# A change to a kernel

A Trainium2 kernel in Tile. Each change is traced through the code before it is run; then its result is given, and at the end why.

## The inputs

From the reference program:

~~~python
D_MODEL = 1024
BATCH = 1
SEQ = 1024
DEPTH = 1
D_MIX = D_MODEL
POOL_WIDTH = D_MIX // 4
POOL_WINDOWS = (2, 4, 8, 16)
N_POOL_GROUPS = len(POOL_WINDOWS)
POOL_GROUP_DIM = POOL_WIDTH // N_POOL_GROUPS
SSD_WIDTH = D_MIX - POOL_WIDTH
SSD_HEAD_DIM = 64
SSD_HEADS = SSD_WIDTH // SSD_HEAD_DIM
SSD_GROUPS = 4
SSD_HEADS_PER_GROUP = SSD_HEADS // SSD_GROUPS
SSD_STATE = 128
SSD_CONV = 4
SSD_CHUNK = 128
SSD_CONV_DIM = SSD_WIDTH + 2 * SSD_GROUPS * SSD_STATE
IN_PROJ_DIM = POOL_WIDTH + SSD_WIDTH + SSD_CONV_DIM + SSD_HEADS
N_EXPERT_GROUPS = 4
EXPERTS_PER_GROUP = 8
N_EXPERTS = N_EXPERT_GROUPS * EXPERTS_PER_GROUP
TOP_K = 2
EXPERT_FF = 512
MOE_BLOCK = 128
NORM_EPS = 1e-6
kernel_name = "hymba_pool_ssd_hmoe_adaln"
_drawn_inputs = setup_inputs
def setup_inputs(seed: int = 0) -> dict:
    key = jax.random.key(seed)
    ks = jax.random.split(key, 24)
    f32 = jnp.float32
    nrm = lambda k, shape, scale: jax.random.normal(k, shape, f32) * scale
    x = jax.random.normal(ks[0], (BATCH, SEQ, D_MODEL), f32)
    c = jax.random.normal(ks[1], (BATCH, D_MODEL), f32)
    w_ada = nrm(ks[2], (DEPTH, D_MODEL, 6 * D_MODEL), D_MODEL ** -0.5)
    b_ada = nrm(ks[3], (DEPTH, 6 * D_MODEL), 0.02)
    w_in = nrm(ks[4], (DEPTH, D_MODEL, IN_PROJ_DIM), D_MODEL ** -0.5)
    w_pool = nrm(ks[5], (DEPTH, N_POOL_GROUPS, POOL_GROUP_DIM, POOL_GROUP_DIM), POOL_GROUP_DIM ** -0.5)
    pool_scale = 1.0 + nrm(ks[6], (DEPTH, POOL_WIDTH), 0.1)
    conv_w = nrm(ks[7], (DEPTH, SSD_CONV, SSD_CONV_DIM), SSD_CONV ** -0.5)
    conv_b = nrm(ks[8], (DEPTH, SSD_CONV_DIM), 0.02)
    dt0 = jnp.exp(jax.random.uniform(ks[9], (DEPTH, SSD_HEADS), f32, np.log(1e-3), np.log(1e-1)))
    dt_bias = dt0 + jnp.log(-jnp.expm1(-dt0))
    a_log = jnp.log(jax.random.uniform(ks[10], (DEPTH, SSD_HEADS), f32, 1.0, 16.0))
    d_skip = 1.0 + nrm(ks[11], (DEPTH, SSD_HEADS), 0.1)
    ssd_norm_w = 1.0 + nrm(ks[12], (DEPTH, SSD_WIDTH), 0.1)
    w_out = nrm(ks[13], (DEPTH, D_MIX, D_MODEL), D_MIX ** -0.5)
    w_group = nrm(ks[14], (DEPTH, D_MODEL, N_EXPERT_GROUPS), D_MODEL ** -0.5)
    b_group = nrm(ks[15], (DEPTH, N_EXPERT_GROUPS), 0.01)
    w_router = nrm(ks[16], (DEPTH, D_MODEL, N_EXPERTS), D_MODEL ** -0.5)
    b_router = nrm(ks[17], (DEPTH, N_EXPERTS), 0.01)
    w13 = nrm(ks[18], (DEPTH, N_EXPERTS, D_MODEL, 2 * EXPERT_FF), D_MODEL ** -0.5)
    w2 = nrm(ks[19], (DEPTH, N_EXPERTS, EXPERT_FF, D_MODEL), EXPERT_FF ** -0.5)
    final_norm_w = 1.0 + nrm(ks[20], (D_MODEL,), 0.1)
    return {"x": x, "c": c, "w_ada": w_ada, "b_ada": b_ada, "w_in": w_in,
            "w_pool": w_pool, "pool_scale": pool_scale, "conv_w": conv_w, "conv_b": conv_b,
            "dt_bias": dt_bias, "a_log": a_log, "d_skip": d_skip, "ssd_norm_w": ssd_norm_w,
            "w_out": w_out, "w_group": w_group, "b_group": b_group, "w_router": w_router,
            "b_router": b_router, "w13": w13, "w2": w2, "final_norm_w": final_norm_w}
def setup_inputs(seed=0):
    import zlib
    import numpy as np
    out = dict(_drawn_inputs(seed))
    spreads = {}
    factors = {'conv_b': 2.933, 'b_group': 96.375, 'b_router': 5.777, 'd_skip': 2.763}
    for name, (base, spread) in spreads.items():
        noise = np.random.default_rng([zlib.crc32(name.encode()), seed]).standard_normal(out[name].shape)
        drawn = base * np.exp(spread * noise) if base else spread * noise
        out[name] = __import__('jax').numpy.asarray(drawn.astype(out[name].dtype))
    for name, factor in factors.items():
        out[name] = (out[name] * factor).astype(out[name].dtype)
    return out
~~~

## The kernel

This version passes the check below. Parts that the changes do not touch are left out, as marked.

~~~python
from contextlib import ExitStack
import concourse.bass as bass
import concourse.tile as tile
from concourse import mybir
from concourse.masks import make_identity
from concourse._compat import with_exitstack
F32 = mybir.dt.float32
F16 = mybir.dt.float16
I32 = mybir.dt.int32
AF = mybir.ActivationFunctionType
ALU = mybir.AluOpType
AX = mybir.AxisListType
PSUM = bass.MemoryType.PSUM
DRAM = bass.MemoryType.DRAM
T = 1024
D = 1024
NT = 8
H = 12
WS = 256.0
HS = 16.0
INV = 1.0 / (WS * HS)
EPS = 1e-6
NE = 32
SENT = 1024
UNROLL = 8
LEAF = 2
NRAW = 16
ROUTE = {3: (0, 4), 6: (4, 3), 7: (7, 1)}
ROUTE_B = {(5, 5): 0}
Q = 4
# ... lines 31 to 39 stand in the diff
                 w_router, b_router, w13, w2, final_norm_w, out, dbg=None):
    nc = tc.nc
    V, A, G, PE, SP = nc.vector, nc.scalar, nc.gpsimd, nc.tensor, nc.sync
    def dump(name, ap):
        if dbg and name in dbg:
# ... lines 45 to 53 stand in the diff
        for _ in range(3):
            V.tensor_tensor(tmp, y, y, op=ALU.mult)
            V.scalar_tensor_tensor(tmp, tmp, -0.5, v, op0=ALU.mult, op1=ALU.mult)
            V.scalar_tensor_tensor(y, tmp, 1.5, y, op0=ALU.add, op1=ALU.mult)
    dram = ctx.enter_context(tc.tile_pool(name="dram", bufs=1, space=DRAM))
    const = ctx.enter_context(tc.tile_pool(name="const", bufs=1))
    h2tab = dram.tile([2 * T + 128, 512], F32, name="h2tab")
    acc = dram.tile([2 * T + 128, 512], F32, name="acc")
# ... lines 62 to 67 stand in the diff
        A.dma_start(vecs[r0:r0 + src.shape[0]], src)
    identf = const.tile([128, 128], F32, name="identf")
    make_identity(nc, identf)
    identh = const.tile([128, 128], F16, name="identh")
    V.tensor_copy(identh, identf)
    onesf = const.tile([128, 128], F32, name="onesf")
    V.memset(onesf, 1.0)
    onesh = const.tile([128, 128], F16, name="onesh")
    V.memset(onesh, 1.0)
# ... lines 77 to 87 stand in the diff
    V.memset(wp, 0.0)
    for g in range(4):
        p0 = 64 * (g % 2)
        later.append((wp[p0:p0 + 64, g // 2, p0:p0 + 64], w_pool[g]))
    invw = const.tile([128, 2], F32, name="invw")
    cnt16 = const.tile([128, 2, 16], F32, name="cnt16")
    G.iota(cnt16, pattern=[[0, 2], [1, 16]], base=1, channel_multiplier=0,
           allow_small_or_imprecise_dtypes=True)
    for g, w in enumerate((2, 4, 8, 16)):
        p0 = 64 * (g % 2)
        V.memset(invw[p0:p0 + 64, g // 2:g // 2 + 1], 1.0 / w)
        V.tensor_scalar(cnt16[p0:p0 + 64, g // 2, :], cnt16[p0:p0 + 64, g // 2, :], float(w), None, op0=ALU.min)
    rc16 = const.tile([128, 2, 16], F32, name="rc16")
    V.reciprocal(rc16, cnt16)
    wr = const.tile([128, 8, 36], F32, name="wr")
    later.append((wr[:, :, 0:4], w_group.rearrange("(k p) n -> p k n", p=128)))
    later.append((wr[:, :, 4:36], w_router.rearrange("(k p) n -> p k n", p=128)))
    dsc = const.tile([128, NE], F32, name="dsc")
    G.iota(dsc, pattern=[[1, NE]], base=0, channel_multiplier=0, allow_small_or_imprecise_dtypes=True)
    pref = const.tile([128, 8], F32, name="pref")
    G.iota(pref, pattern=[[-1, 8]], base=8, channel_multiplier=0, allow_small_or_imprecise_dtypes=True)
    tokp = const.tile([128, NT], F32, name="tokp")
    G.iota(tokp, pattern=[[128, NT]], base=0, channel_multiplier=1, allow_small_or_imprecise_dtypes=True)
    halfc = const.tile([128, 1], F32, name="halfc")
    V.memset(halfc[0:64], 0.0)
    V.memset(halfc[64:128], 1.0)
# ... lines 114 to 120 stand in the diff
    scT = const.tile([128, 8], F32, name="scT")
    g2h = const.tile([128, 512], F32, name="g2h")
    adc = const.tile([128, 3, 2], F32, name="adc")
    V.memset(adc, 0.0)
    V.memset(adc[:, 1:3, 0:1], 1.0)
    V.memset(adc[0:64, 1, 0:1], INV)
    V.memset(adc[0:64, 2, 1:2], 1.0)
    dtt = const.tile([128, NT, H], F32, name="dtt")
    acs = const.tile([128, NT, H], F32, name="acs")
# ... lines 130 to 136 stand in the diff
    yps = [ypool.tile([128, T], F32, name=f"yps{j}") for j in range(2)]
    ypl = [t.bitcast(F16).rearrange("p (a n) -> p a n", a=2) for t in yps]
    st_w = ExitStack()
    st_b = ExitStack()
    hpool = st_b.enter_context(tc.tile_pool(name="hpool", bufs=1))
    hT = [hpool.tile([128, 2, T], F16, name=f"hT{k}") for k in range(8)]
    win = st_b.enter_context(tc.tile_pool(name="win", bufs=3))
    st_m = ExitStack()
# ... lines 145 to 150 stand in the diff
    man = tc.manual_schedule(engines=MANUAL0)
    man.__enter__()
    MORD = [6, 10, 0, 1, 7, 11, 2, "u1", 8, 12, 3, 4, 9, 13, 5, "u0"]
    mw, zw = [], []
    def load_m(now=True):
        if len(mw) == len(MORD):
            return
        m = MORD[len(mw)]
        c0 = 128 * int(m[1]) if isinstance(m, str) else 1024 + 128 * m
        r = win.tile([128, 8, 128], F32, name="win")
        SP.dma_start(r, w_in[:, c0:c0 + 128].rearrange("(k p) n -> p k n", p=128))
        t = whl.tile([128, 2, 8, 128], F16, name="whl")
# ... lines 163 to 169 stand in the diff
            return
        ts = []
        for h in range(2):
            r = win.tile([128, 4, 192], F32, name="win")
            SP.dma_start(r, w_in[h * 512:(h + 1) * 512, 256 + 192 * g:448 + 192 * g].rearrange("(k p) n -> p k n", p=128))
            t = wzl.tile([128, 2, 4, 192], F16, name="wz")
            split(t[:, 0], t[:, 1], r)
            ts.append(t)
        zw.append(ts)
    def ada_step(s, k, po, pool, tag):
        for h in range(2):
            t = pool.tile([128, D], F32, name=tag)
            SP.dma_start(t, w_ada[k * 128:(k + 1) * 128, (2 * s + h) * D:(2 * s + h + 1) * D])
            for j in (2 * h, 2 * h + 1):
                mm(po[32 * j:32 * j + 1, :], cs[:, k:k + 1], t[:, (j % 2) * 512:(j % 2) * 512 + 512], k == 0, k == 7)
    def ada_begin(s):
        brow = adp.tile([128, 512], F32, name="brow")
        V.memset(brow, 0.0)
        for j in range(4):
            SP.dma_start(brow[32 * j:32 * j + 1, :], b_ada[4 * s + j:4 * s + j + 1])
        po = bank("zp")
        V.memset(po, 0.0)
        return brow, po
    def ada_end(brow, po):
# ... lines 194 to 210 stand in the diff
    ss = pa.tile([128, NT], F32, name="ss")
    rs = pa.tile([128, NT], F32, name="rs")
    rt = pa.tile([128, NT], F32, name="rt")
# ... lines 214 to 239 stand in the diff
        av = pa.tile([128, 2, 2], F32, name="av", bufs=2)
        V.tensor_reduce(av, pc[:, 0:256].rearrange("p (b s e r) -> p s b e r", b=2, s=2, e=2)[:, :, :, :, 0], axis=AX.X, op=ALU.add)
# ... lines 242 to 359 stand in the diff
    pm = st_m.enter_context(tc.tile_pool(name="pm", bufs=1, side="right"))
    xtok = pb.tile([128, NT, 768], F32, name="xtok")
    gss = pb.tile([128, 4, NT], F32, name="gss")
    grs = pb.tile([128, 4, NT], F32, name="grs")
    grt = pb.tile([128, 4, NT], F32, name="grt")
    ev = {}
# ... lines 366 to 379 stand in the diff
            PE.transpose(pt[:, i * 128:(i + 1) * 128], t[:, (4 * q + i) * 128:(4 * q + i + 1) * 128], identf)
        A.activation(xtok[:, 4 * q:4 * q + 4, j * 128:(j + 1) * 128], pt.rearrange("p (c n) -> p c n", c=4), AF.Copy)
    def pool_tile(j, ps):
        u = pm.tile([128, T], F32, name="uT", bufs=1)
        A.activation(u, ps, AF.Copy, scale=INV)
        src, w = u, 1
        for step in range(2 * j + 2):
            dst = pm.tile([128, T], F32, name="xT", bufs=2)
            last = step == 2 * j + 1
            p0 = 64 if last else 0
            V.tensor_tensor(dst[p0:, w:], src[p0:, w:], src[p0:, :T - w], op=ALU.add)
            V.tensor_copy(dst[p0:, 0:w], src[p0:, 0:w])
            if last:
                V.tensor_copy(dst[0:64], src[0:64])
            src, w = dst, 2 * w
        h16 = pm.tile([128, 16], F32, name="h16", bufs=2)
        V.tensor_tensor(h16, src[:, 0:16], rc16[:, j, :], op=ALU.mult)
        V.tensor_tensor(src[:, 0:16], h16, u[:, 0:16], op=ALU.subtract)
        V.scalar_tensor_tensor(src[:, 16:], src[:, 16:], invw[:, j:j + 1], u[:, 16:], op0=ALU.mult, op1=ALU.subtract)
        for h in range(2):
            after(5 + h, pool_mm, j, src, h)
    def pool_mm(j, src, h):
        pt = bank("ab")
        mm(pt, wp[:, j, :], src[:, 512 * h:512 * h + 512], True, True)
        split(ypl[j][:, 0, 512 * h:512 * h + 512], ypl[j][:, 1, 512 * h:512 * h + 512], pt, HS)
    def finish(i, ps):
        m = MORD[i]
# ... lines 407 to 431 stand in the diff
        ps = bank("zp")
        for k in range(8):
            for n, (a, b) in enumerate(PASS):
                mm(ps[:, 0:192], hT[k][:, a, t * 128:(t + 1) * 128], zw[g][k // 4][:, b, k % 4, :],
                   k == 0 and n == 0, k == 7 and n == 2)
        zt = pb.tile([128, 192], F32, name="zt", bufs=2)
        A.activation(zt, ps[:, 0:192], AF.Silu, scale=INV)
        y = yb[:, t, 192 * g:192 * g + 192]
        V.tensor_tensor(y, y, zt, op=ALU.mult)
        A.activation(zt, y, AF.Square, accum_out=gss[:, g, t:t + 1])
        step = 4 if g == 3 else 8
        if t % step == step - 1:
            q = slice(t + 1 - step, t + 1)
            v = gss[:, g, q]
            V.tensor_scalar(v, v, 1.0 / (192 * HS * HS), EPS * HS * HS, op0=ALU.mult, op1=ALU.add)
            rsqrt(grs[:, g, q], grt[:, g, q], v)
            for c_ in range(t + 1 - step, t + 1):
                yn = yb[:, c_, 192 * g:192 * g + 192]
                V.tensor_scalar(yn, yn, grs[:, g, c_:c_ + 1], None, op0=ALU.mult)
    def sm(name):
        return pb.tile([128, NT, H], F32, name=name)
    def flat(t):
        return t.rearrange("p a b -> p (a b)")
    sa, sb_, sc_ = sm("sa"), sm("sb"), sm("sc")
    def dt_math():
# ... lines 457 to 472 stand in the diff
    def dt_decay():
        pcs = bank("st")
        mm(pcs[:, 0:96], uinc, flat(sa), True, True)
        mm(pcs[:, 96:192], onesf, flat(sa), True, True)
        V.tensor_copy(flat(acs), pcs[:, 0:96])
        V.tensor_tensor(flat(dte), pcs[:, 96:192], flat(acs), op=ALU.subtract)
        A.activation(flat(cdec), pcs[:, 96:192], AF.Exp)
        A.activation(eout, acs, AF.Exp)
        A.activation(dte, dte, AF.Exp)
        V.tensor_scalar(eout, eout, HS * HS, None, op0=ALU.mult)
        V.tensor_tensor(dte, dte, dtt, op=ALU.mult)
        ptr = bank("ab")
        PE.transpose(ptr[0:96, 0:128], flat(acs), identf)
        acsT = pb.tile([128, 128], F32, name="acsT")
        V.tensor_copy(acsT[0:96], ptr[0:96, 0:128])
        G.dma_start(acsd, acsT[0:96])
        V.tensor_scalar(acs, acs, -1.0, None, op0=ALU.mult)
    U = {}
    def ssd_pre(g, us):
        hs = slice(3 * g, 3 * g + 3)
        for u in us:
            q2 = slice(2 * u, 2 * u + 2)
# ... lines 495 to 511 stand in the diff
            q2 = slice(2 * u, 2 * u + 2)
            xg = xtok[:, q2, 192 * g:192 * g + 192].rearrange("p c (r d) -> p c r d", r=3)
            xw = pb.tile([128, 2, 3, 64], F32, name="xw", bufs=2)
# ... lines 515 to 523 stand in the diff
            U[g, u].update(xh=xh, xd=xd)
    def ssd_a(g, u):
        bT, cT = bcT[6 + g], bcT[10 + g]
        abc = U[g, u]["abc"]
        pt = bank("ab").rearrange("p (a n) -> p a n", a=4)
        for i in range(2):
            ts = slice((2 * u + i) * 128, (2 * u + i + 1) * 128)
            mm(pt[:, i, :], bT[:, ts], cT[:, ts], True, True)
        for i in range(2):
            ts = slice((2 * u + i) * 128, (2 * u + i + 1) * 128)
            PE.transpose(pt[:, 2 + i, :], bT[:, ts], identf)
# ... lines 535 to 541 stand in the diff
                               mh[:, 0].rearrange("p a b c -> p (a b c)"), op0=ALU.mult, op1=ALU.subtract)
        U[g, u].update(btok=btok, mh=mh)
    S = {}
    def ssd_b(g, c_):
        u, i = divmod(c_, 2)
        xh, xd, btok, mh = (U[g, u][n] for n in ("xh", "xd", "btok", "mh"))
        hs = slice(3 * g, 3 * g + 3)
        ts = slice(c_ * 128, (c_ + 1) * 128)
        if c_ == 0:
            S[g] = pb.tile([128, 3, 64], F32, name="S", bufs=2)
            V.memset(S[g], 0.0)
        s = S[g]
        py = bank("py")
        pst = bank("st")
        if c_ < NT - 1:
            mm(pst[:, 0:192], btok[:, i, :], xd[:, i].rearrange("p r d -> p (r d)"), True, True)
        mm(py[:, 192:384], bcT[10 + g][:, ts], s.rearrange("p r d -> p (r d)"), True, True)
        for r in range(3):
            rs_ = slice(64 * r, 64 * r + 64)
            for n, (a, b) in enumerate(PASS):
                mm(py[:, rs_], mh[:, a, i, r, :], xh[:, b, i, rs_], n == 0, n == 2)
        if c_ < NT - 1:
            V.tensor_tensor(s, s, cdec[:, c_, hs, None].to_broadcast([128, 3, 64]), op=ALU.mult)
            V.tensor_tensor(s.rearrange("p r d -> p (r d)"), s.rearrange("p r d -> p (r d)"), pst[:, 0:192], op=ALU.add)
        y = yb[:, c_, 192 * g:192 * g + 192]
        y3 = y.rearrange("p (r d) -> p r d", r=3)
        dx = pb.tile([128, 3, 64], F32, name="dx", bufs=2)
        V.tensor_tensor(dx, xtok[:, c_, 192 * g:192 * g + 192].rearrange("p (r d) -> p r d", r=3),
                        hb[:, 2, hs, None].to_broadcast([128, 3, 64]), op=ALU.mult)
        V.tensor_tensor(y3, py[:, 192:384].rearrange("p (r d) -> p r d", r=3),
                        eout[:, c_, hs, None].to_broadcast([128, 3, 64]), op=ALU.mult)
        V.tensor_tensor(dx, dx, py[:, 0:192].rearrange("p (r d) -> p r d", r=3), op=ALU.add)
        V.tensor_tensor(y3, y3, dx, op=ALU.add)
    pieces = []
    add = pieces.append
    def add_m(i):
        for q in range(4):
            add((m_piece, (i, q)))
    def add_mz(ms, zs_):
        a = [(m_piece, (i, q)) for i in ms for q in range(4)]
# ... lines 582 to 603 left out
    def at(n, f, *a):
        ev.setdefault(n, []).append((f, a))
    for g in range(4):
# ... lines 607 to 609 left out
        for u in range(4):
            at(pos[2 * u] - 3, ssd_a, g, u)
        at(pos[0] - 5, ssd_pre, g, (0, 1))
        at(pos[0] - 2, ssd_x, g, (0, 1))
        at(pos[0] - 4, ssd_exp, g, (0, 1))
        at(pos[4] - 4, ssd_exp, g, (2, 3))
        at(pos[4] - 5, ssd_pre, g, (2, 3))
        at(pos[4] - 3, ssd_x, g, (2, 3))
        for c_ in range(8):
            at(pos[c_], ssd_b, g, c_)
    ada = {}
    def ada_rest(n):
# ... lines 622 to 625 left out
        if k == 7:
            adr = ada_end(*ada[s])
            V.tensor_scalar(adr, adr, adc[:, s, 0:1], adc[:, s, 1:2], op0=ALU.mult, op1=ALU.add)
            for i, j in ((2 * s - 2, 0), (2 * s - 1, 2)):
                for h in range(2):
                    G.dma_start(adad[i:i + 1, h * 512:(h + 1) * 512], adr[32 * (j + h):32 * (j + h) + 1, :])
    wos, wpool, wslots = [], [], []
    def load_wo(k):
        if k == 0:
            st_m.close()
            wpool.append(st_w.enter_context(tc.tile_pool(name="wo", bufs=1, side="right")))
        r = win.tile([128, D], F32, name="win")
        split_wo(k, r, wpool[0].tile([128, D], F32, name=f"wo{k}"))
    def split_wo(k, r, slot):
        t = slot.bitcast(F16).rearrange("p (a n) -> p a n", a=2)
        wslots.append(slot)
        SP.dma_start(r, w_out[k * 128:(k + 1) * 128])
        A.activation(t[:, 0], r, AF.Copy, scale=nwc[:, k:k + 1])
# ... lines 644 to 660 stand in the diff
        for f, a in ev[i]:
            f(*a)
    man.__exit__(None, None, None)
    dump("y", yb)
    dump("xtok", xtok)
    dump("dtt", dtt)
    dump("acs", acs)
    st_b.close()
    st_x = ExitStack()
    eraw = st_x.enter_context(tc.tile_pool(name="eraw", bufs=1))
    raw = [eraw.tile([128, D], F32, name=f"raw{i}") for i in range(NRAW)]
# ... lines 672 to 678 left out
    def load_to(n):
        for i in range(loaded[0], min(n, 12 * NE)):
            e, k = divmod(i, 12)
            ld = SP.dma_start(ring[i % NR],
# ... lines 683 to 688 left out
    st_r = ExitStack()
    pc1 = st_r.enter_context(tc.tile_pool(name="pc1", bufs=1))
    psc = st_r.enter_context(tc.tile_pool(name="psc", bufs=1, space=PSUM))
    st_c = ExitStack()
    pcx = st_c.enter_context(tc.tile_pool(name="pcx", bufs=2))
    wpool.append(st_w.enter_context(tc.tile_pool(name="wo2", bufs=1, side="right")))
    x2s, xcb, h2b = ([eraw.tile([128, D], F32, name=f"{n}{i}") for i in range(2)] for n in ("x2", "xc", "h2"))
    for k in range(NWO, 8):
        split_wo(k, x2s[k % 2], wpool[1].tile([128, D], F32, name=f"wo{k}"))
    g1b = eraw.tile([128, D], F32, name="g1b")
    sh2 = eraw.tile([128, D], F32, name="sh2")
    sc2 = eraw.tile([128, D], F32, name="sc2")
    ring = (raw + [ybf[:, k * D:(k + 1) * D] for k in range(6)] + yps + wslots + xcb + [g1b] + h2b[:1] + x2s[1:]
            + [sc2, sh2] + h2b[1:] + x2s[:1])
    NR = len(ring)
    G.dma_start(g1b, adad[0:1].to_broadcast([128, D]))
    G.dma_start(sh2, adad[1:2].to_broadcast([128, D]))
    G.dma_start(sc2, adad[2:3].to_broadcast([128, D]))
# ... lines 707 to 710 left out
    for h in range(2):
        G.dma_start(g2h[64 * h:64 * h + 64, :], adad[3:4, h * 512:(h + 1) * 512].to_broadcast([64, 512]))
    zt = h2b[1][0:64]
    V.memset(zt, 0.0)
    G.dma_start(h2tab[2 * T:].rearrange("(p r) d -> p (r d)", r=2), zt)
    G.dma_start(acc[2 * T:].rearrange("(p r) d -> p (r d)", r=2), zt)
    tini = h2b[0].rearrange("p (j r) -> p j r", r=2)[0:64]
    V.memset(tini, 0.0)
    G.iota(tini[:, :, 0], pattern=[[0, 512]], base=SENT, channel_multiplier=1, allow_small_or_imprecise_dtypes=True)
    G.dma_start(table.rearrange("(b s e) r -> s b e r", b=16, s=64), tini.rearrange("p (b e) r -> p b e r", b=16))
# ... lines 721 to 730 left out
    oha = pc1.tile([128, NT, NE], F16, name="oha")
    ent = pc1.tile([128, NT, 2, 2], F32, name="ent")
    dsti = pc1.tile([128, NT, 2], I32, name="dsti")
    def c_trans(i):
        pt = psc.tile([128, 6, 128], F32, name="py", bufs=1)
        for k in range(6):
            PE.transpose(pt[:, k, :], yb[:, i, k * 128:(k + 1) * 128], identf)
        yT = pcx.tile([128, 2, 6, 128], F16, name="yT")
        A.activation(yT[:, 0], pt, AF.Copy)
        V.tensor_tensor(yT[:, 1], pt, yT[:, 0], op=ALU.subtract)
        yTs[i] = yT
    def c_load(i):
        xcs[i] = xcb[i % 2]
        SP.dma_start(xcs[i], x[i * 128:(i + 1) * 128])
    def c_proj(i, hooks):
        ts = slice(i * 128, (i + 1) * 128)
        yT = yTs.pop(i)
        po = [psc.tile([128, 512], F32, name="po", bufs=3) for _ in range(2)]
        for k in range(8):
            for f in hooks.get(k, ()):
                f()
            for n, (a, b) in enumerate(PASS):
                l = ypl[k][:, a, ts] if k < 2 else yT[:, a, k - 2, :]
                for h in range(2):
                    mm(po[h], l, wos[k][:, b, h * 512:(h + 1) * 512], k == 0 and n == 0, k == 7 and n == 2)
        x2, h2 = x2s[i % 2], h2b[i % 2]
        xc = xcs.pop(i)
        for h in range(2):
            c = slice(512 * h, 512 * h + 512)
            V.tensor_tensor(x2[:, c], po[h], g1b[:, c], op=ALU.mult)
            V.tensor_tensor(x2[:, c], x2[:, c], xc[:, c], op=ALU.add)
        G.dma_start(acc[2 * i * 128:2 * (i + 1) * 128].rearrange("(p r) d -> p (r d)", r=2), x2)
        q = slice(i, i + 1)
        for h in range(2):
            A.activation(h2[:, 512 * h:512 * h + 512], x2[:, 512 * h:512 * h + 512], AF.Square, accum_out=xs2[:, i, h:h + 1])
        V.tensor_tensor(xss[:, q], xs2[:, i, 0:1], xs2[:, i, 1:2], op=ALU.add)
        V.tensor_scalar(xss[:, q], xss[:, q], 1.0 / D, EPS, op0=ALU.mult, op1=ALU.add)
        rsqrt(xrs[:, q], xrt[:, q], xss[:, q])
    def c_h2(i):
        x2, h2 = x2s[i % 2], h2b[i % 2]
        st = V.scalar_tensor_tensor(h2, x2, xrs[:, i:i + 1], sc2, op0=ALU.mult, op1=ALU.mult)
        if i == NT - 1:
            tc.add_manual_dep(st.ins, lastd[0].ins.name, mybir.DependencyInfo(
                mybir.DependencyClass.Sync, mybir.DependencyReason.DATA), reason="the slots first")
        V.tensor_tensor(h2, h2, sh2, op=ALU.add)
        G.dma_start(h2tab[2 * i * 128:2 * (i + 1) * 128].rearrange("(p r) d -> p (r d)", r=2), h2)
    def c_turn(i):
        x2 = x2s[i % 2]
        h2T = pcx.tile([128, 8, 128], F32, name="h2T")
        for a in range(2):
            ph = psc.tile([128, 4, 128], F32, name="ph", bufs=2)
            for k in range(4):
                PE.transpose(ph[:, k, :], x2[:, (4 * a + k) * 128:(4 * a + k + 1) * 128], identf)
# ... lines 784 to 829 left out
        V.tensor_tensor(m2, m2, m1, op=ALU.subtract)
        V.tensor_tensor(m2, m2, og, op=ALU.mult)
# ... lines 832 to 836 left out
        V.tensor_reduce(pg, ge, axis=AX.X, op=ALU.add)
        V.tensor_scalar(gm, md, 1.0, None, op0=ALU.add)
        V.tensor_tensor(gm, gm, pg, op=ALU.mult)
# ... lines 840 to 844 left out
    def place(c0, n):
# ... lines 846 to 852 left out
        ds_ = pc1.tile([128, n, NE], F32, name=f"ds{c0}")
# ... lines 854 to 860 left out
        for i in range(n):
            for j in range(2):
                st = G.indirect_dma_start(out=table, out_offset=bass.IndirectOffsetOnAxis(ap=dsti[:, c0 + i, j:j + 1], axis=0),
# ... lines 864 to 919 left out
    def gather(e, b):
        xg = xg0[e % 2] if b == 0 else xg1[e % 2] if b == 1 else xg2[b % 2]
# ... lines 922 to 952 left out
        for xg, xT in preps:
# ... lines 954 to 961 left out
        V.scalar_tensor_tensor(y, p2, gt, g2h, op0=ALU.mult, op1=ALU.mult)
        return y, ix
    def scatter(y, ix):
        G.indirect_dma_start(out=acc, out_offset=bass.IndirectOffsetOnAxis(ap=ix, axis=0),
                             in_=y, in_offset=None, compute_op=ALU.add)
# ... lines 967 to 1048 left out
        A.activation(j, t, AF.Square, accum_out=fss[:, q])
# ... lines 1050 to 1077 left out
~~~

## The check

Each version is built for the chip and then run in the instruction-level simulator with its race detector on. The run must end, and the outputs must be finite and agree with the reference within bounds. A version can fail by a data race, a semaphore race, a deadlock, NaN or inf, wrong values, a read of memory that it has not written, or a refusal by the build. The simulator fills memory that was never written with NaN and refuses most reads of bytes that still belong to an earlier tile. Tile gives a tile its slot at its first write; tiles of one tag take their slots in the order in which the code first writes them, while other ready work may be reordered; a deadlock over slots is found when the kernel is built.

## Change 1, to the kernel above

~~~diff
--- before.py
+++ after.py
@@ -31,9 +31,9 @@
 YBF = {1: 1, 2: 2, 3: 3, 5: 4, 6: 5, 7: 6}
 PASS = ((0, 0), (0, 1), (1, 0))
 NWO = 6
-MANUAL0 = {mybir.EngineType.PE, mybir.EngineType.DVE, mybir.EngineType.Activation}
+MANUAL0 = {mybir.EngineType.PE, mybir.EngineType.DVE, mybir.EngineType.Activation, mybir.EngineType.SP}
 MANUAL = {mybir.EngineType.PE}
-MANUALD = MANUAL0 | {mybir.EngineType.Pool, mybir.EngineType.SP}
+MANUALD = MANUAL0 | {mybir.EngineType.Pool}
 @with_exitstack
 def block_kernel(ctx: ExitStack, tc: tile.TileContext, x, c, w_ada, b_ada, w_in, w_pool, pool_scale,
                  conv_w, conv_b, dt_bias, a_log, d_skip, ssd_norm_w, w_out, w_group, b_group,
@@ -45,9 +45,11 @@
             G.dma_start(dbg[name], ap)
     def mm(o, l, r, start, stop):
         return PE.matmul(o, l, r, start=start, stop=stop, skip_group_check=True)
-    def split(hi, lo, src, scale=WS):
-        A.activation(hi, src, AF.Copy, scale=scale)
-        V.scalar_tensor_tensor(lo, src, scale, hi, op0=ALU.mult, op1=ALU.subtract)
+    def split(hi, lo, src, scale=WS, parts=(0, 1)):
+        if 0 in parts:
+            A.activation(hi, src, AF.Copy, scale=scale)
+        if 1 in parts:
+            V.scalar_tensor_tensor(lo, src, scale, hi, op0=ALU.mult, op1=ALU.subtract)
     def rsqrt(y, tmp, v):
         V.tensor_scalar(y.bitcast(I32), v.bitcast(I32), 1, None, op0=ALU.logical_shift_right)
         V.tensor_scalar(y.bitcast(I32), y.bitcast(I32), -1.0, float(0x5F3759DF), op0=ALU.mult, op1=ALU.add)
@@ -62,6 +64,8 @@
     table = dram.tile([NE * T, 2], F32, name="table")
     adad = dram.tile([4, D], F32, name="adad")
     acsd = dram.tile([NT * H, 128], F32, name="acsd")
+    hb = const.tile([128, 3, H], F32, name="hb")
+    aneg = const.tile([128, H], F32, name="aneg")
     vecs = const.tile([128, 128], F32, name="vecs")
     V.memset(vecs, 0.0)
     for r0, src in ((0, c), (8, conv_w), (64, conv_b), (78, ssd_norm_w), (84, pool_scale)):
@@ -77,11 +81,8 @@
     uinc = const.tile([128, 128], F32, name="uinc")
     G.affine_select(uinc, onesf, pattern=[[1, 128]], base=0, channel_multiplier=-1,
                     compare_op=ALU.is_ge, fill=0.0)
-    negm = const.tile([128, 128], F32, name="negm")
-    V.tensor_scalar(negm, uinc, 1.0, 1e30, op0=ALU.subtract, op1=ALU.mult)
     ustr = const.tile([128, 128], F16, name="ustr")
     V.tensor_sub(ustr, uinc, identf)
-    hb = const.tile([128, 3, H], F32, name="hb")
     lbias = const.tile([128, 36], F32, name="lbias")
     later = [(lbias[:, 0:4], b_group.to_broadcast([128, 4])), (lbias[:, 4:36], b_router.to_broadcast([128, 32]))]
     wp = const.tile([128, 2, 128], F32, name="wp")
@@ -114,7 +115,8 @@
     colv = const.tile([128, 128], F32, name="colv")
     nwc = const.tile([128, 8], F32, name="nwc")
     wdt = const.tile([128, 8, H], F32, name="wdt")
-    wdh = const.tile([128, 2, 8, H], F16, name="wdh")
+    wdh = const.tile([128, 2, 8, 32], F16, name="wdh")
+    V.memset(wdh, 0.0)
     cs = const.tile([128, 8], F32, name="cs")
     cw = const.tile([128, 4, 14], F32, name="cw")
     shT = const.tile([128, 8], F32, name="shT")
@@ -130,7 +132,6 @@
     eout = const.tile([128, NT, H], F32, name="eout")
     dte = const.tile([128, NT, H], F32, name="dte")
     cdec = const.tile([128, NT, H], F32, name="cdec")
-    aneg = const.tile([128, H], F32, name="aneg")
     st_y = ExitStack()
     ypool = st_y.enter_context(tc.tile_pool(name="ypool", bufs=1, side="right"))
     yb = ypool.tile([128, NT, 768], F32, name="yb")
@@ -145,6 +146,8 @@
     whl = st_m.enter_context(tc.tile_pool(name="whl", bufs=3, side="right"))
     wzl = st_b.enter_context(tc.tile_pool(name="wzl", bufs=4))
     psb = st_b.enter_context(tc.tile_pool(name="psb", bufs=1, space=PSUM))
+    st_t = ExitStack()
+    pst_ = st_t.enter_context(tc.tile_pool(name="pst", bufs=1, space=PSUM))
     adp = st_b.enter_context(tc.tile_pool(name="adp", bufs=1))
     def bank(name):
         return psb.tile([128, 512], F32, name=name)
@@ -163,7 +166,7 @@
         mw.append(t)
         if now:
             split(t[:, 0], t[:, 1], r)
-        return lambda: split(t[:, 0], t[:, 1], r)
+        return lambda part: split(t[:, 0], t[:, 1], r, parts=(part,))
     def load_z():
         g = len(zw)
         if g == 4:
@@ -194,17 +197,37 @@
         adr = adp.tile([128, 512], F32, name="adr")
         V.tensor_tensor(adr, po, brow, op=ALU.add)
         return adr
+    pbc = st_b.enter_context(tc.tile_pool(name="pbc", bufs=2))
+    def conv(m, ps, tag, pool):
+        t = pool.tile([128, T], F32, name=tag, bufs=2)
+        A.activation(t, ps, AF.Identity, bias=colv[:, 64 + m:65 + m], scale=cw[:, 3, m:m + 1])
+        for s in (1, 2, 3):
+            V.scalar_tensor_tensor(t[:, s:], ps[:, :T - s], cw[:, 3 - s, m:m + 1], t[:, s:], op0=ALU.mult, op1=ALU.add)
+        A.activation(t, t, AF.Silu)
+        return t
+    mps = {}
+    def m_piece(i, q):
+        if q == 0:
+            mps[i] = psp.tile([128, T], F32, name="proj", bufs=2)
+        if q == 1:
+            load_m()
+        ps, t = mps[i], mw[i]
+        for k in (2 * q, 2 * q + 1):
+            for n, (a, b) in enumerate(PASS):
+                for h in range(2):
+                    hs = slice(512 * h, 512 * h + 512)
+                    mm(ps[:, hs], t[:, a, k, :], hT[k][:, b, hs], k == 0 and n == 0, k == 7 and n == 2)
+        if q == 3:
+            finish(i, ps)
     st_a = ExitStack()
     pa = st_a.enter_context(tc.tile_pool(name="pa", bufs=1))
-    pw = st_a.enter_context(tc.tile_pool(name="pw", bufs=4))
     brow1 = pa.tile([128, D], F32, name="brow1")
     V.memset(brow1, 0.0)
     for i in range(2):
-        A.dma_start(brow1[64 * i:64 * i + 1, :], b_ada[2 * i:2 * i + 2].rearrange("(o r) n -> o (r n)", o=1))
+        G.dma_start(brow1[64 * i:64 * i + 1, :], b_ada[2 * i:2 * i + 2].rearrange("(o r) n -> o (r n)", o=1))
     pv = bank("ab")
     PE.transpose(pv[:, 0:128], vecs, identf)
     V.tensor_copy(colv, pv[:, 0:128])
-    A.activation(cs, colv[:, 0:8], AF.Silu)
     V.tensor_scalar(cw, colv[:, 8:64].rearrange("p (w m) -> p w m", w=4), INV, None, op0=ALU.mult)
     V.tensor_scalar(nwc[:, 0:2], colv[:, 84:86], WS, None, op0=ALU.mult)
     V.tensor_scalar(nwc[:, 2:8], colv[:, 78:84], WS, None, op0=ALU.mult)
@@ -214,26 +237,26 @@
     xts, xnT, wad = [], [], {}
     def x_load(half):
         for i in range(4 * half, 4 * half + 4):
-            xt = pa.tile([128, D], F32, name="xt", bufs=NT)
+            xt = pa.tile([128, D], F32, name="xt", bufs=12)
             SP.dma_start(xt, x[i * 128:(i + 1) * 128])
             xts.append(xt)
     def ada_load(j):
-        for i in range(2):
-            t = pw.tile([128, 8, 256], F32, name="wada")
-            SP.dma_start(t, w_ada[:, i * D + 256 * j:i * D + 256 * j + 256].rearrange("(k p) n -> p k n", p=128))
-            wad[j, i] = t
-    def ada_pre():
-        po = bank("st")
-        V.memset(po[:, 0:256], 0.0)
-        return po
-    def ada_cols(j, po=None):
-        po = po or ada_pre()
+        for h in range(2):
+            for i in range(2):
+                t = pa.tile([128, D], F32, name="xt", bufs=12)
+                t = t.rearrange("p (k n) -> p k n", k=4)
+                SP.dma_start(t, w_ada[512 * h:512 * h + 512, i * D + 256 * j:i * D + 256 * j + 256]
+                             .rearrange("(k p) n -> p k n", p=128))
+                wad[j, i, h] = t
+    def ada_mm(j):
         for k in range(8):
             for i in range(2):
                 p0 = 64 * i + 32 * (k % 2)
-                mm(po[p0:p0 + 1, 0:256], cs[:, k:k + 1], wad[j, i][:, k, :], k < 2, k >= 6)
+                mm(po[p0:p0 + 1, 0:256], cs[:, k:k + 1], wad[j, i, k // 4][:, k % 4, :], k < 2, k >= 6)
         adr = pa.tile([128, 256], F32, name="adj", bufs=2)
         V.tensor_tensor(adr, po[:, 0:256], brow1[:, 256 * j:256 * j + 256], op=ALU.add)
+        return adr
+    def ada_cols(j, adr):
         pc = bank("ab")
         for b in range(2):
             PE.transpose(pc[:, b * 128:(b + 1) * 128], adr[:, b * 128:(b + 1) * 128], identf)
@@ -242,118 +265,138 @@
         V.tensor_scalar(shT[:, 2 * j:2 * j + 2], av[:, 0, :], HS, None, op0=ALU.mult)
         V.tensor_scalar(scT[:, 2 * j:2 * j + 2], av[:, 1, :], HS, HS, op0=ALU.mult, op1=ALU.add)
     x_load(0)
+    x_load(1)
     ada_load(0)
-    x_load(1)
     sm_ = [load_m(False) for _ in range(2)]
     for j in (1, 2, 3):
         ada_load(j)
     ybf = yb.rearrange("p c n -> p (c n)")
     for k in range(8):
         xnT.append(ybf[:, k * T:(k + 1) * T] if k < 6 else pa.tile([128, T], F32, name="xnT", bufs=2))
-    def x_square(half):
-        for i in range(4 * half, 4 * half + 4):
-            junk = pa.tile([128, D], F32, name="junk", bufs=1)
-            A.activation(junk, xts[i], AF.Square, accum_out=ss[:, i:i + 1])
+    def x_square(*ids):
+        for i in ids:
+            A.activation(xnT[7], xts[i], AF.Square, accum_out=ss[:, i:i + 1])
     def x_norm(half):
         q = slice(4 * half, 4 * half + 4)
         V.tensor_scalar(ss[:, q], ss[:, q], 1.0 / D, EPS, op0=ALU.mult, op1=ALU.add)
         rsqrt(rs[:, q], rt[:, q], ss[:, q])
         for i in range(4 * half, 4 * half + 4):
-            if i < 6:
+            if i % 4 == 3:
+                A.activation(xts[i], xts[i], AF.Copy, scale=rs[:, i:i + 1])
+            else:
                 V.tensor_scalar(xts[i], xts[i], rs[:, i:i + 1], None, op0=ALU.mult)
-            else:
-                A.activation(xts[i], xts[i], AF.Copy, scale=rs[:, i:i + 1])
-    def x_turn(half):
-        pts = [bank("py"), bank("zp")]
-        if half == 0:
-            for _ in range(2):
-                pt = psb.tile([128, T], F32, name="proj", bufs=2)
-                pts += [pt[:, 0:512], pt[:, 512:1024]]
-        for k in range(8):
-            pt = pts[k % len(pts)]
+    turns = []
+    def x_turn(half, ks, act):
+        if not turns:
+            turns.extend([bank("py"), bank("zp")])
+            turns.extend(pst_.tile([128, 512], F32, name=f"tr{i}") for i in range(4))
+        for k in ks:
+            pt = turns[(8 * half + k) % 6]
             for t in range(4):
                 PE.transpose(pt[:, t * 128:(t + 1) * 128], xts[4 * half + t][:, k * 128:(k + 1) * 128], identf)
             dst = xnT[k][:, half * 512:half * 512 + 512]
-            if half and k % 2:
+            if k in act:
                 A.activation(dst, pt, AF.Copy)
             else:
                 V.tensor_copy(dst, pt)
     last = [None]
-    def h_tile(k, half):
+    def h_tiles(j, half):
         hs = slice(512 * half, 512 * half + 512)
-        A.activation(hT[k][:, 0, hs], xnT[k][:, hs], AF.Identity, bias=shT[:, k:k + 1], scale=scT[:, k:k + 1])
-        if k % 2:
-            V.tensor_scalar(xnT[k][:, hs], xnT[k][:, hs], scT[:, k:k + 1], shT[:, k:k + 1], op0=ALU.mult, op1=ALU.add)
-        else:
-            A.activation(xnT[k][:, hs], xnT[k][:, hs], AF.Identity, bias=shT[:, k:k + 1], scale=scT[:, k:k + 1])
-        V.tensor_tensor(hT[k][:, 1, hs], xnT[k][:, hs], hT[k][:, 0, hs], op=ALU.subtract)
-    def h_mm(j, half):
+        hf = {}
+        for k in (2 * j, 2 * j + 1):
+            A.activation(hT[k][:, 0, hs], xnT[k][:, hs], AF.Identity, bias=shT[:, k:k + 1], scale=scT[:, k:k + 1])
+            hf[k] = pa.tile([128, 512], F32, name="hf", bufs=4)
+            V.tensor_scalar(hf[k], xnT[k][:, hs], scT[:, k:k + 1], shT[:, k:k + 1], op0=ALU.mult, op1=ALU.add)
+        for k in (2 * j, 2 * j + 1):
+            V.tensor_tensor(hT[k][:, 1, hs], hf[k], hT[k][:, 0, hs], op=ALU.subtract)
+    def h_mm(j, half, ps=(0, 1), ks=(0, 1)):
         hs = slice(512 * half, 512 * half + 512)
-        for k in (2 * j, 2 * j + 1):
-            for p, w in zip(pro, mw):
+        for k in ks:
+            k += 2 * j
+            for p in ps:
                 for n, (a, b) in enumerate(PASS):
-                    last[0] = mm(p[:, hs], w[:, a, k, :], hT[k][:, b, hs], k == 0 and n == 0, k == 7 and n == 2)
-    def h_pair(j, half):
-        h_tile(2 * j, half)
-        h_tile(2 * j + 1, half)
-        h_mm(j, half)
-    def dt_mm(t):
-        for k in range(8):
+                    last[0] = mm(pro[p][:, hs], mw[p][:, a, k, :], hT[k][:, b, hs], k == 0 and n == 0, k == 7 and n == 2)
+    def dt_mm(half):
+        hs = slice(512 * half, 512 * half + 512)
+        p = pdt[half]
+        for k2 in (0, 4):
             for n, (a, b) in enumerate(PASS):
-                mm(pdt[:, t * 12:t * 12 + 12], hT[k][:, a, t * 128:(t + 1) * 128], wdh[:, b, k, :],
-                   k == 0 and n == 0, k == 7 and n == 2)
-    x_square(0)
+                for k in range(k2, k2 + 4):
+                    mm(p[32 * (k % 4):32 * (k % 4) + 32, :], wdh[:, a, k, :], hT[k][:, b, hs],
+                       k < 4 and n == 0, k >= 4 and n == 2)
+        s = pa.tile([128, 512], F32, name="hf", bufs=4)
+        V.tensor_copy(s, p)
+        return s
+    def dt_turn(half, s):
+        for t in range(4):
+            PE.transpose(pdT[half][:, t, :, :].rearrange("p k h -> p (k h)"), s[:, 128 * t:128 * t + 128], identf)
+    junk = pa.tile([128, 1], F32, name="junk")
+    A.activation(junk, onesf[:, 0:1], AF.Silu)
+    x_square(0, 1, 2, 3)
+    A.activation(cs, colv[:, 0:8], AF.Silu)
     for i, src in enumerate((dt_bias, a_log, d_skip)):
-        A.dma_start(hb[:, i, :], src.to_broadcast([128, H]))
-    A.dma_start(wdt, w_in[:, 2816:2828].rearrange("(k p) n -> p k n", p=128))
+        G.dma_start(hb[:, i, :], src.to_broadcast([128, H]))
+    G.dma_start(wdt, w_in[:, 2816:2828].rearrange("(k p) n -> p k n", p=128))
     x_norm(0)
-    x_turn(0)
-    x_square(1)
+    x_square(4, 5, 6, 7)
+    po = bank("st")
+    V.memset(po[:, 0:256], 0.0)
+    x_turn(0, range(8), (1, 3, 4, 5, 6, 7))
+    x_norm(1)
     for f in sm_:
-        f()
-    po0 = ada_pre()
-    x_norm(1)
-    ada_cols(0, po0)
-    pro = [psb.tile([128, T], F32, name="proj", bufs=2) for _ in range(2)]
-    x_turn(1)
-    h_tile(0, 0)
-    h_tile(1, 0)
+        f(0)
+    x_turn(1, range(4), (1, 3))
+    for f in sm_:
+        f(1)
+    adr = ada_mm(0)
+    x_turn(1, range(4, 8), (5, 7))
+    ada_cols(0, adr)
+    st_t.close()
+    psp = st_b.enter_context(tc.tile_pool(name="psp", bufs=1, space=PSUM))
+    pro = [psp.tile([128, T], F32, name="proj", bufs=2) for _ in range(2)]
+    h_tiles(0, 0)
     h_mm(0, 0)
-    ada_cols(1)
-    h_tile(0, 1)
-    h_tile(1, 1)
-    for k in (2, 3):
-        for j in range(2):
-            h_tile(k, j)
-    h_mm(0, 1)
-    ada_cols(2)
-    h_mm(1, 0)
-    h_mm(1, 1)
-    for k in (4, 5):
-        for j in range(2):
-            h_tile(k, j)
-    ada_cols(3)
-    h_mm(2, 0)
-    h_mm(2, 1)
-    for k in (6, 7):
-        for j in range(2):
-            h_tile(k, j)
-    h_mm(3, 0)
-    h_mm(3, 1)
+    h_tiles(0, 1)
+    adr = ada_mm(1)
+    h_mm(0, 1, ks=(0,))
+    ada_cols(1, adr)
+    h_mm(0, 1, ks=(1,))
+    for j in (1, 2):
+        h_tiles(j, 0)
+        adr = ada_mm(j + 1)
+        h_tiles(j, 1)
+        h_mm(j, 0)
+        ada_cols(j + 1, adr)
+        h_mm(j, 1)
+    for half in range(2):
+        h_tiles(3, half)
+    V.tensor_scalar(wdh[:, 0, :, 0:H], wdt, WS, None, op0=ALU.mult)
+    V.scalar_tensor_tensor(wdh[:, 1, :, 0:H], wdt, WS, wdh[:, 0, :, 0:H], op0=ALU.mult, op1=ALU.subtract)
+    load_m()
+    bcT = {}
+    for half in range(2):
+        h_mm(3, half, (0,))
+    bcT[6] = conv(6, pro[0], "bT", pbc)
+    for half in range(2):
+        h_mm(3, half, (1,))
+    pdt = [bank("zp"), bank("py")]
+    ds_ = [dt_mm(h) for h in range(2)]
+    m_piece(2, 0)
+    pdT = [bank(n).rearrange("p (t k h) -> p t k h", t=4, k=4) for n in ("ab", "st")]
+    for h in range(2):
+        dt_turn(h, ds_[h])
+    bcT[10] = conv(10, pro[1], "cT", pbc)
+    A.activation(aneg, hb[:, 1, :], AF.Exp)
     for dst, src in later:
         ld = G.dma_start(dst, src)
         tc.add_manual_dep(ld.ins, last[0].ins.name, mybir.DependencyInfo(
             mybir.DependencyClass.Sync, mybir.DependencyReason.DATA), reason="after the large loads")
-    load_m()
-    V.tensor_scalar(wdh[:, 0], wdt, WS, None, op0=ALU.mult)
-    V.scalar_tensor_tensor(wdh[:, 1], wdt, WS, wdh[:, 0], op0=ALU.mult, op1=ALU.subtract)
-    pdt = bank("zp")
-    for t in range(NT):
-        dt_mm(t)
     man.__exit__(None, None, None)
     man = tc.manual_schedule(engines=MANUAL)
     man.__enter__()
-    V.scalar_tensor_tensor(dtt, pdt[:, 0:96].rearrange("p (c h) -> p c h", h=H), INV,
+    for h in range(2):
+        V.tensor_reduce(dtt[:, 4 * h:4 * h + 4, :], pdT[h].rearrange("p t k h -> p t h k")[:, :, 0:H, :], axis=AX.X, op=ALU.add)
+    V.scalar_tensor_tensor(dtt, dtt, INV,
                            hb[:, 0, None, :].to_broadcast([128, NT, H]), op0=ALU.mult, op1=ALU.add)
     st_a.close()
     pb = st_b.enter_context(tc.tile_pool(name="pb", bufs=1))
@@ -366,14 +409,6 @@
     cur = [0]
     def after(n, f, *a):
         ev.setdefault(cur[0] + n, []).append((f, a))
-    bcT = {}
-    def conv(m, ps, tag, bufs):
-        t = (pm if tag == "xT" else pb).tile([128, T], F32, name=tag, bufs=bufs)
-        A.activation(t, ps, AF.Identity, bias=colv[:, 64 + m:65 + m], scale=cw[:, 3, m:m + 1])
-        for s in (1, 2, 3):
-            V.scalar_tensor_tensor(t[:, s:], ps[:, :T - s], cw[:, 3 - s, m:m + 1], t[:, s:], op0=ALU.mult, op1=ALU.add)
-        A.activation(t, t, AF.Silu)
-        return t
     def xtrans(j, t, q):
         pt = bank("ab")
         for i in range(4):
@@ -407,25 +442,11 @@
         if isinstance(m, str):
             pool_tile(int(m[1]), ps)
         elif m >= 6:
-            bcT[m] = conv(m, ps, "bT" if m < 10 else "cT", 2)
+            bcT[m] = conv(m, ps, "bT" if m < 10 else "cT", pbc)
         else:
-            t = conv(m, ps, "xT", 2)
+            t = conv(m, ps, "xT", pm)
             for q in range(2):
                 after(3 + q, xtrans, m, t, q)
-    mps = {}
-    def m_piece(i, q):
-        if q == 0:
-            mps[i] = psb.tile([128, T], F32, name="proj", bufs=2)
-        if q == 1:
-            load_m()
-        ps, t = mps[i], mw[i]
-        for k in (2 * q, 2 * q + 1):
-            for n, (a, b) in enumerate(PASS):
-                for h in range(2):
-                    hs = slice(512 * h, 512 * h + 512)
-                    mm(ps[:, hs], t[:, a, k, :], hT[k][:, b, hs], k == 0 and n == 0, k == 7 and n == 2)
-        if q == 3:
-            finish(i, ps)
     def z_piece(g, t):
         if t == 0:
             load_z()
@@ -457,16 +478,14 @@
         V.tensor_scalar(sa, dtt, -1.0, None, op0=ALU.mult)
         V.tensor_tensor(sa, sa, dtt, op=ALU.min)
         A.activation(sa, sa, AF.Exp)
-        A.activation(aneg, hb[:, 1, :], AF.Exp)
         V.tensor_scalar(sb_, sa, 2.0, None, op0=ALU.add)
         V.reciprocal(sb_, sb_)
         V.tensor_tensor(sa, sa, sb_, op=ALU.mult)
         V.tensor_tensor(sb_, sa, sa, op=ALU.mult)
-        V.tensor_scalar(sc_, sb_, 2.0 / 17, 2.0 / 15, op0=ALU.mult, op1=ALU.add)
-        for n in (13, 11, 9, 7, 5, 3, 1):
-            V.tensor_tensor(sc_, sc_, sb_, op=ALU.mult)
-            V.tensor_scalar(sc_, sc_, 2.0 / n, None, op0=ALU.add)
-        V.tensor_tensor(sc_, sc_, sa, op=ALU.mult)
+        V.tensor_scalar(sc_, sb_, 2.0 / 17, None, op0=ALU.mult)
+        for n in (15, 13, 11, 9, 7, 5, 3):
+            V.scalar_tensor_tensor(sc_, sc_, 2.0 / n, sb_, op0=ALU.add, op1=ALU.mult)
+        V.scalar_tensor_tensor(sc_, sc_, 2.0, sa, op0=ALU.add, op1=ALU.mult)
         V.scalar_tensor_tensor(dtt, dtt, 0.0, sc_, op0=ALU.max, op1=ALU.add)
         V.scalar_tensor_tensor(sa, dtt, -1.0, aneg[:, None, :].to_broadcast([128, NT, H]), op0=ALU.mult, op1=ALU.mult)
         V.tensor_scalar(hb[:, 2, :], hb[:, 2, :], HS * HS, None, op0=ALU.mult)
@@ -495,17 +514,13 @@
             abc = pb.tile([128, 2, 384], F32, name="abc", bufs=3)
             G.dma_start(abc, acsd.rearrange("(c h) l -> c (h l)", c=NT)[q2, 384 * g:384 * g + 384]
                         .rearrange("(o c) n -> o c n", o=1).to_broadcast([128, 2, 384]))
-            G.tensor_tensor(abc.rearrange("p c (r l) -> p (c r) l", r=3), abc.rearrange("p c (r l) -> p (c r) l", r=3),
-                            negm[:, None, :].to_broadcast([128, 6, 128]), op=ALU.add)
+            d = abc.rearrange("p c (r l) -> p c r l", r=3)
+            G.tensor_tensor(d, d, acs[:, q2, hs, None].to_broadcast([128, 2, 3, 128]), op=ALU.add)
             U[g, u] = {"abc": abc}
     def ssd_exp(g, us):
         for u in us:
             abc = U[g, u]["abc"]
-            for i in range(2):
-                for r in range(3):
-                    h = 3 * g + r
-                    sl = abc[:, i, 128 * r:128 * r + 128]
-                    A.activation(sl, sl, AF.Exp, bias=acs[:, 2 * u + i, h:h + 1])
+            A.activation(abc, abc, AF.Exp)
     def ssd_x(g, us):
         hs = slice(3 * g, 3 * g + 3)
         for u in us:
@@ -515,9 +530,7 @@
             xh = pb.tile([128, 2, 2, 192], F16, name="xh", bufs=3)
             xd = pb.tile([128, 2, 3, 64], F32, name="xd", bufs=3)
             V.tensor_tensor(xw, xg, dtt[:, q2, hs, None].to_broadcast([128, 2, 3, 64]), op=ALU.mult)
-            for i in range(2):
-                for r in range(3):
-                    A.activation(xd[:, i, r, :], xg[:, i, r, :], AF.Copy, scale=dte[:, 2 * u + i, 3 * g + r:3 * g + r + 1])
+            G.tensor_tensor(xd, xg, dte[:, q2, hs, None].to_broadcast([128, 2, 3, 64]), op=ALU.mult)
             xwf = xw.rearrange("p c r d -> p c (r d)")
             A.activation(xh[:, 0], xwf, AF.Copy, scale=HS)
             V.scalar_tensor_tensor(xh[:, 1], xwf, HS, xh[:, 0], op0=ALU.mult, op1=ALU.subtract)
@@ -535,7 +548,11 @@
         btok = pb.tile([128, 2, 128], F32, name="btok", bufs=2)
         A.activation(btok, pt[:, 2:4, :], AF.Copy)
         dec = abc.rearrange("p c (r l) -> p c r l", r=3)
-        V.tensor_tensor(dec, dec, pt[:, 0:2, None, :].to_broadcast([128, 2, 3, 128]), op=ALU.mult)
+        cb = pb.tile([128, 2, 128], F32, name="cb", bufs=2)
+        V.tensor_tensor(cb, pt[:, 0:2, :], uinc[:, None, :].to_broadcast([128, 2, 128]), op=ALU.mult)
+        for i in range(2):
+            V.scalar_tensor_tensor(dec[:, i], dec[:, i], 1.0, cb[:, i, None, :].to_broadcast([128, 3, 128]),
+                                   op0=ALU.min, op1=ALU.mult)
         mh = pb.tile([128, 2, 2, 3, 128], F16, name="mh", bufs=2)
         A.activation(mh[:, 0], dec, AF.Copy, scale=HS)
         V.scalar_tensor_tensor(mh[:, 1].rearrange("p a b c -> p (a b c)"), flat(abc), HS,
@@ -644,17 +661,16 @@
         V.scalar_tensor_tensor(t[:, 1], r, nwc[:, k:k + 1], t[:, 0], op0=ALU.mult, op1=ALU.subtract)
         wos.append(t)
     for n in range(16):
-        at(2 * n + 1 if n < 8 else n + 8, ada_rest, n)
+        at((1, 3, 5, 6, 8, 9, 11, 12, 15, 16, 17, 18, 20, 21, 22, 23)[n], ada_rest, n)
     for k in range(NWO):
         at(wo0 + k, load_wo, k)
-    at(3, dt_decay)
+    at(6, dt_decay)
     at(base[1] - 6, load_z)
-    for i in range(2):
-        finish(i, pro[i])
     dt_math()
     for i, (f, a) in enumerate(pieces):
         cur[0] = i
-        f(*a)
+        if i:
+            f(*a)
         for f, a in ev.pop(i, ()):
             f(*a)
     for i in sorted(ev):
~~~

### Trace

1. Hunks in order.
   - SP joins MANUAL0. MANUALD stays the same set.
   - `split` takes `parts`.
   - `hb` and `aneg` move up; `negm` goes; `wdh` becomes [128,2,8,32] with a memset.
   - PSUM: `proj` leaves `psb` for `psp`; `pst_` (tr0-3) lives before it.
   - `conv` and `m_piece` move up; bT/cT move to `pbc`.
   - `pw` goes; tag `xt` gets 12 slots shared by x and w_ada tiles.
   - `po` is zeroed once; `x_turn` rotates six banks; `hf` replaces in-place xnT; `junk` becomes xnT[7].
   - dt projection becomes four column tiles plus transposes and a reduce.
   - First convs and `m_piece(2, 0)` move into the prologue; the loop skips piece 0.
   - `dt_math` is refactored.
   - The mask moves from before Exp to after it; `xd` moves to GpSimd.
   - Event times for `ada_rest` and `dt_decay` change.

2. PSUM space. `psb` holds ab, st, py, zp = 4 banks, `pst_` 4 more: 8. `st_t.close()` precedes opening `psp`, whose two [128,1024] f32 slots take 4 banks. Total 8 again. `pst_` is the top PSUM pool when closed, since `pbc` and `pa` are SBUF. It fits.

3. SBUF with `pa` open, bytes per partition.
   - const about 12160, hpool 32768, win 12288, wzl 12288, adp 4096, pbc 16384.
   - pa: xt 49152, brow1 4096, xnT 8192, hf 8192, adj 2048, small 192 = 71872.
   - Right side: yb 24576, yps 8192, whl 12288 = 45056.
   - Sum about 207000, against about 208 KiB.

   With `pb` open:
   - the same left base is about 90000, pb is 62976 including `cb` 2048;
   - right is 45056 plus pm 12416.
   - Sum about 210500, leaving about 2,300. It fits.

4. Can SP in program order deadlock? SP order is x 0-7, ada0 (slots 8-11), m6, m10, ada1, ada2, ada3, then `load_m()`. ada1 needs xts 0-3 freed by `x_turn(0, ...)`, which needs only x. ada2 needs ada0's slots, freed by `ada_mm(0)`, which stands on PE ahead of `x_turn(1, range(4, 8), ...)`. ada3 needs those of xts 4-7, freed by that `x_turn`. Neither needs ada1, ada2 or ada3. m6 and m10 precede ada1, so `f(0)` never waits behind it. The third `load_m` has win's and whl's third slots. No cycle.

5. xnT[7] as square scratch: both `x_square` calls precede `x_turn(0, ...)`, whose k=7 copy overwrites the left half; `x_turn(1, ...)` the right. No square follows, so the data survive.

6. `po` zeroed once: each `ada_mm` writes one row at 0, 32, 64, 96 (M=1). Other rows stay 0 and are finite for the add and transpose. Start falls at k<2, once per quadrant, with k and k+2 accumulating. The Trainium skill (PSUM page) says first_mm clears bits over the bank and written quadrants, not data. Rows 1-31 keep zeros.

7. Order of coefficients: `ada_cols(0, ...)` precedes `h_tiles(0, 0)`; `ada_cols(1, ...)` precedes `h_tiles(1, 0)`; the loop's `ada_cols(j + 1, adr)` gives 2, then 3 before `h_tiles(3, half)`. `hf`: two per call, four slots, written and read by the Vector engine in order.

8. dt path. `mm(p[32*(k%4)...], wdh[:, a, k, :], hT[k][:, b, hs])` gives [32,512] at quadrant k%4. Start is at k 0-3, n=0; the last adds are k 4-7. Columns 12-31 of wdh are zero by memset. The copy `s` is [128,512]; the transpose of tile t gives [token, (k h)]; the reduce over k of `[:, :, 0:H, :]` fills dtt[:, 4h:4h+4, :]. INV and hb follow. Banks zp and py were last used by `x_turn`; ab by `ada_cols(3)`, st by `ada_mm(3)`: all released earlier. `s` is read before `st_a.close()`, and Tile tracks the reuse.

9. Prologue `m_piece(2, 0)`: mps[2] takes pro[0]'s slot after `conv(6, pro[0], ...)`, issued earlier; mw[2] comes from the `load_m()` above. MORD[0]=6 and MORD[1]=10 match the two convs. That pieces[0] is `(m_piece, (2, 0))` lies in left-out lines; the shown ones agree.

10. Does `ada_rest` collide with z on zp? New spans are 1-12 and 15-23; the old ones were 1-15 and 16-23. Any z piece inside the old spans would have blocked the passing in-order PE too, and the new spans cover no index outside 1-23; only the piece at 16, which stood between the old spans, is newly inside. Likely closed.

11. `dt_decay` at 6: does `ssd_pre` for group 0 come later? It is at pos[0]-5. `ssd_x` at pos[0]-2 needs xtok tiles 0 and 1; tile 1 finishes at piece 7, with transposes at 10 and 11. So pos[0] is about 13 or more and `ssd_pre` about 8. acs is negated by then. The lines setting pos are left out.

12. `dt_math`: new form 2 + b(2/3 + ... + b(2/15 + 2b/17)), times sa. Same polynomial as before. aneg is written from `hb` in the prologue.

13. The decay without mask: `d` = acs[l]-acs[s], and Exp runs on all l. For l<s this is positive; with A up to 16 and dt perhaps 0.2, 128 steps can pass 88, so Exp may give +inf. Does it travel? `op0=ALU.min` with 1.0 turns +inf to 1, then `cb`, zero where uinc is 0, makes it 0. No inf times zero arises, because min comes first. For l>=s the difference is at most 0, so min changes nothing beyond rounding. bT·cT gives [s,l] and uinc keeps l>=s. The remaining risk is a check on intermediates; the stated check asks for finite outputs.

14. Legality: GpSimd's adds and `xd` use SBUF only. `cb` has one PSUM input. STT operands are SBUF. The single Exp over [128,2,384] replaces six with bias.

15. Forecast: no certain fault. The riskiest access is the unmasked Exp's possible inf, closed by the min before the multiply; next are the thin SBUF margin and the unseen pieces[0]. The version is expected to pass.

Verdict before the run: it passes the check (chance of passing: 73 in 100).

### Result

The version produced NaN or inf.

~~~text
NonfiniteError: dt.float32@abc_1650_set:[[768, 128], [1, 768]]_acted has 18191 nonfinite elements, 18.504842122395836%
~~~

## Trying a fix

Step 13 found it: the unmasked `A.activation(abc, abc, AF.Exp)` in `ssd_exp` overflows for l < s. The message's 18191 nonfinite elements, 18.5% of a [128, 768] `abc` tile, are this infinity, refused before `ALU.min` in `ssd_a` runs. The exponent itself needs a cap at zero.

~~~diff
--- before.py
+++ after.py
@@ -521,4 +521,5 @@
         for u in us:
             abc = U[g, u]["abc"]
+            V.tensor_scalar(abc, abc, 0.0, None, op0=ALU.min)
             A.activation(abc, abc, AF.Exp)
     def ssd_x(g, us):
~~~

The exponent is now at most 0, so Exp stays within about 1. For l >= s the difference is at most 0 beyond rounding and is unchanged; for l < s the zeros of `cb` still mask the product. The clamp works in place, so it takes no slot and no space, and Tile orders it between the GpSimd add and Exp. What remains is a second fault hidden behind this one, in the later stages that the stopped run had not reached. Chance of passing: 85 in 100.

The patched version passed the check.

The run confirms that capping the exponent before `AF.Exp` removes the overflow and that no second fault stops the check; the patched version was not run on a chip. This cures the fault and keeps the mask in `cb`. It gives up the direct step from the GpSimd add to Exp, since a Vector instruction now stands between. The `1.0` `ALU.min` in `ssd_a` looks redundant but was not tested alone. The cap could also stand after the add in `ssd_pre`.

## Why change 1 failed

The rule that decides the case is in the check's own list: "NaN or inf" is a fault, and the message shows that an intermediate tile counts as well as an output. An fp32 exp overflows a little above 88. Before the change, adding `negm` ahead of Exp protected these lines: masked exponents were near −1e30, whose exp is 0.

On a chip, any overflow value of 1 or more, +inf included, becomes 1 through `min` and then 0 through `cb`, by the code. The Trainium skill (activation tables) sends finite inputs at or above a function's high threshold to a saturation cubic. If its value for these exponents is at least 1, which was not measured here, only the checker objects, and the cap leaves the masked product as it was.

The trace in hindsight. Step 13 went wrong in its conclusion. It named the mechanism, "Exp may give +inf", and correctly showed that `min` precedes the multiply. It then set the case aside with "the stated check asks for finite outputs", which took only half of the check. Its own figures, A to 16 and dt 0.2 over 128 steps, give about 410, far past 88. That made overflow probable, not a residual risk. The diff itself shows the protection going, in the hunk that replaces the `negm` addition.

Step 15 repeated the error by calling the inf closed. The SBUF sums in step 3 recount to about 207000 and 210500, and the event spans in step 10 recount as stated. The patched version leaves all of these as they were, since its cap works in place and takes no tile.

To carry over. When a change moves a causal mask from before Exp to after it, bound the unmasked exponent: this checker rejects an inf in the intermediate even if a later `min` and zero multiply would erase it.
